# A change to a kernel

A Trainium2 kernel in raw Bass. Each change is traced through the code before it is run; then its result is given, and at the end why.

## The inputs

From the reference program:

~~~python
D_MODEL = 1024
BATCH = 1
SEQ = 256
DEPTH = 2
CHUNK = 64
N_MIXERS = 2
HEAD_SIZE = 64
N_HEADS = D_MODEL // HEAD_SIZE
D_FF = 4 * D_MODEL
CONV_WIDTH = 3
D_DECAY_LORA = 64
D_AAA_LORA = 64
D_MV_LORA = 32
D_GATE_LORA = 160
N_CONV_LAYERS = (DEPTH + 1) // 2
N_RWKV_LAYERS = DEPTH // 2
N_VRES = max(N_RWKV_LAYERS - 1, 0)
N_MOD = 6
NORM_EPS = 1e-6
GN_EPS = 64e-5
Q_BLOCK = 128
HEAD_DIM = 64
A_HEADS = D_MODEL // HEAD_DIM
A_KV_HEADS = 4
IDX_HEADS = 8
IDX_DIM = 64
TOPK_MAX = 256
B_HEADS = D_MODEL // HEAD_DIM
D_FF_2 = 4 * D_MODEL
ROPE_THETA = 10000.0
EPS = 1e-6
N_A = DEPTH // 2
N_B = DEPTH - N_A
A_Q = A_HEADS * HEAD_DIM
A_KV = A_KV_HEADS * HEAD_DIM
A_QI = IDX_HEADS * IDX_DIM
A_IN = A_Q + 2 * A_KV + A_QI + IDX_DIM + IDX_HEADS
A_SPLITS = [A_Q, A_Q + A_KV, A_Q + 2 * A_KV, A_Q + 2 * A_KV + A_QI, A_Q + 2 * A_KV + A_QI + IDX_DIM]
B_QK = B_HEADS * HEAD_DIM
B_KV_IN = 2 * B_QK + B_HEADS
_drawn_inputs = setup_inputs
def setup_inputs(seed=0):
    out = dict(first_inputs(seed))
    for name, value in second_inputs(seed + 1).items():
        if name != "x":
            out[name + "_2"] = value
    return out
def setup_inputs(seed=0):
    import zlib
    import numpy as np
    out = dict(_drawn_inputs(seed))
    spreads = {}
    factors = {'rw_w1': 6.603,
     'rw_w2': 5.769,
     'rw_a0': 2.797,
     'rw_a1': 3.127,
     'rw_a2': 2.884,
     'rw_ln_w': 2.964,
     'rw_ln_b': 4.306,
     'g_kv_2': 29.45,
     'g_attn_b_2': 28.976,
     'g_mlp_2': 4.816,
     'g_final_2': 30.468}
    for name, (base, spread) in spreads.items():
        noise = np.random.default_rng([zlib.crc32(name.encode()), seed]).standard_normal(out[name].shape)
        drawn = base * np.exp(spread * noise) if base else spread * noise
        out[name] = __import__('jax').numpy.asarray(drawn.astype(out[name].dtype))
    for name, factor in factors.items():
        out[name] = (out[name] * factor).astype(out[name].dtype)
    return out
~~~

## The kernel

This version passes the check below. Parts that the changes do not touch are left out, as marked.

~~~python
from contextlib import ExitStack
import concourse.bass as bass
import numpy as np
from concourse import mybir
ALU = mybir.AluOpType
ACT = mybir.ActivationFunctionType
F32 = mybir.dt.float32
F32R = mybir.dt.float32r
AX_X = mybir.AxisListType.X
P = 128
SEQ = 256
D = 1024
KT = D // P
QT = SEQ // P
FF = 4 * D
GROUPS = FF // D
HD = 64
HEADS = D // HD
# ... lines 19 to 23 left out
UPD = D // UC
# ... lines 25 to 39 left out
CONST_PARTS = ((("ident", P), ("mean", P), ("ones", P), ("rot", P)),
# ... lines 41 to 50 left out
def constant_table():
# ... lines 52 to 57 left out
    put("ident", np.eye(P))
    put("mean", np.full((P, P), 1.0 / D))
# ... lines 60 to 84 left out
def build(nc, A, out):
    with ExitStack() as ctx:
# ... lines 87 to 97 left out
        def at(name, shape, off, dt=F32):
            return nc.alloc_sbuf_tensor_at(name, shape, dt, offset=off)
# ... lines 100 to 102 left out
        FMB = 4 * KT * SEQ
# ... lines 104 to 109 left out
        x = new("x", [P, QT, D])
        act_off = [here(FMB) for _ in range(4)]
        h_hi, h_lo, z_hi, z_lo = (at(n, FM, o, F32R) for n, o in zip(("h_hi", "h_lo", "z_hi", "z_lo"), act_off))
        tmp_off = top[0]
        tmp = new("tmp", FM)
        sq_off = top[0]
        sq = new("sq", FM)
        r_off = [here(FMB) for _ in range(6)]
# ... lines 118 to 136 left out
        ident, mean_w, ones_w, head_ones, head_mean, rot_w = (c_(n) for n in ("ident", "mean", "ones", "head_ones", "head_mean", "rot"))
        level_t = c_("level_t").rearrange("p (j q) -> p j q", j=6)
        eye = c_("eye")
        admit, causal = c_("admit"), c_("causal")
        PACK = P + SEQ
# ... lines 142 to 148 stand in the diff
        gated_f = at("gated_f", [P, 2, HALF], tmp_off + 4096)
        gate_rows = [at(f"gate_row{i}", [P, D], o) for i, o in enumerate((sq_off + 4096, scr_off + 20 * 1024, sq_off + 4096, r_off[0]))]
        final_row, out_row = at("final_row", [P, D], r_off[0] + 4096), at("out_row", [P, D], r_off[0])
# ... lines 152 to 158 stand in the diff
        PADT = SEQ + 2
        u_pad = at("u_pad", [P, KT, PADT], scr_off)
        conv_y = at("conv_y", [P, 2, SEQ], scr_off + 8320)
        zf = [at(f"zf{i}", [P, 2, SEQ], scr_off + 12 * 1024 + 2048 * i) for i in range(2)]
        relu_b = [at(f"relu{i}", [P, 2, SEQ], scr_off + 16 * 1024 + 2048 * i) for i in range(2)]
        RW = [at(f"rw{i}", FM, r_off[i]) for i in range(6)]
        rw_r, rw_k, rw_v, rw_c, rw_a, rw_kk = RW
        lora1 = at("lora1", [P, KT, RD + RA + RG], scr_off)
        lora_w2 = at("lora_w2", [P, D], scr_off + 9216)
        lora_a2 = lora_w2
        lora_g2a = at("lora_g2a", [P, D], scr_off + 14336)
        lora_g2b = at("lora_g2b", [32, D], scr_off + 18432)
        lora_h = at("lora_h", [P, 4, SEQ], scr_off + 22528)
        lora1_mu = at("lora1_mu", [P, KT, RD + RA + RG], r_off[3])
        LORA_COLS = ((0, RD, 1), (RD, RD + RA, 4), (RD + RA, RD + RA + RG, 5))
        mixf = at("mixf", [P, 4, SEQ], r_off[5])
        ka_mix, ss_inv = at("ka_mix", FM, act_off[2]), at("ss_inv", FM, act_off[3])
# ... lines 176 to 182 left out
        def pair_new(name, shape, dt=F32):
            off = act_off[0] + next_at[0]
# ... lines 185 to 204 left out
        q_fm = at("q_fm", FM, r_off[0])
        kA_fm = at("kA_fm", [P, 2, SEQ], r_off[1])
        k_dup = at("k_dup", [P, KV_HEADS, SEQ], r_off[1] + 2048)
        qi_fm = at("qi_fm", [P, 4, SEQ], r_off[2])
        ki_fm = at("ki_fm", [P, 1, SEQ], r_off[2] + 4096)
        vA_tok = at("vA_tok", [P, QT, 256], r_off[2] + 5120)
        kB_fm = at("kB_fm", FM, r_off[1])
        vB_tok = at("vB_tok", [P, QT, D], r_off[2])
        rope_in = [at(f"rope_in{i}", [P, 2, SEQ], r_off[3] + 2048 * i) for i in range(2)]
        rope_c = at("rope_c", [P, 2, SEQ], r_off[3] + 4096)
        sel_bias = at("sel_bias", [P, PACK], r_off[3] + 6144)
        score = at("score", [P, PACK], r_off[4])
        score_r = [at(f"score_r{i}", [P, 2, SEQ], r_off[4] + 2048 + 2048 * i) for i in range(2)]
        top8 = at("top8", [P, QT, 8], r_off[4] + 6144)
        wi_tok = at("wi_tok", [P, QT, IDX_HEADS], r_off[4] + 6208)
        cum_k = at("cum_k", [P, HEADS, SEQ], r_off[3])
# ... lines 221 to 228 left out
        pair_logit = [at(f"pair_logit{i}", [P, 2, PACK], r_off[5] + 3072 * i) for i in range(2)]
# ... lines 230 to 232 left out
        out_tok = at("out_tok", [P, QT, D], scr_off)
        assert top[0] <= nc.sbuf_usable_end, (top[0], nc.sbuf_usable_end)
        acc = [ctx.enter_context(nc.psum_tensor(f"acc{i}", [P, 2, SEQ], F32)) for i in range(4)]
        un = [ctx.enter_context(nc.psum_tensor(f"un{i}", [P, 2, SEQ], F32)) for i in range(2)]
        stat_ps = ctx.enter_context(nc.psum_tensor("stat_ps", [P, 2, SEQ], F32))
        misc = ctx.enter_context(nc.psum_tensor("misc", [P, 2, SEQ], F32))
        GN_GROUPS = ((0, 2), (2, 4), (4, 6), (6, 8))
        gn_bank, bonus_bank = acc, (un[0], un[1], un[0], un[1])
# ... lines 241 to 253 left out
        def cols(w, c0, n=UC, r0=0):
            return [(0, n, w[r0:r0 + D, c0:c0 + n].rearrange("(t p) n -> p t n", p=P))]
# ... lines 256 to 271 left out
        def add_mlp(w1, w2):
            first = len(units)
            for g in range(GROUPS):
                for j in range(UPD):
                    add(cols(w1, g * D + j * UC))
                add_wide(w2, g * D)
            return first
        w_in_a, w_kv = A["w_in_a_2"][0], A["w_kv_b_2"]
        U_CONV_IN = add_dense(A["conv_w_in"][0], 3 * D)
        U_CONV_OUT = add_wide(A["conv_w_out"][0])
        U_MLP = [add_mlp(A["mlp_w1"][0], A["mlp_w2"][0])]
        U_RWK = add_dense(A["rw_w_rkv"][0, 1], D)
        U_RWR = add_dense(A["rw_w_rkv"][0, 0], D)
        U_RWV = add_dense(A["rw_w_rkv"][0, 2], D)
        U_RWO = add_wide(A["rw_w_o"][0])
        U_MLP.append(add_mlp(A["mlp_w1"][1], A["mlp_w2"][1]))
        A_K, A_V, A_QI, A_KI = D, D + 256, D + 512, D + 1024
# ... lines 289 to 299 left out
        U_F = add([(0, HEADS, cols(w_kv, 2 * D, HEADS)[0][2]), (HEADS, 32, cols(w_kv, 0, 32 - HEADS)[0][2])])
        U_QB = add_dense(A["w_q_b_2"][0], D)
        for j in range(UPD):
            add(cols(w_kv, j * UC))
            add(cols(w_kv, D + j * UC))
# ... lines 305 to 319 left out
        V_MLP = [13]
        V_RKV = V_MLP[0] + 16
        V_MLP.append(V_RKV + 12)
        V_A = V_MLP[1] + 16
        V_MLP.append(V_A + 9)
        V_B = V_MLP[2] + 16
        V_MLP.append(V_B + 13)
# ... lines 327 to 330 left out
        N_CONV, N_MLP0, N_RW, N_MLP1, N_FIN1, N_A, N_MLP2, N_B, N_MLP3, N_OUT = range(10)
        N_MLP = [N_MLP0, N_MLP1, N_MLP2, N_MLP3]
        H_BASE = {N_CONV: 0, N_MLP0: 8, N_MLP1: 16, N_A: 24, N_MLP2: 32, N_B: 40, N_MLP3: 56}
# ... lines 334 to 343 left out
        TURNED = (N_CONV, N_MLP0, N_RW, N_MLP1, N_A, N_MLP2, N_B, N_MLP3)
        def xs_of(n):
            return xs_rw if n == N_RW else xs_sq
# ... lines 347 to 358 left out
        def raw_tile(t):
            return (acc[0], acc[1], stat_ps, misc)[t][:, 0, :] if t < 4 else acc[2 + t % 2][:, (t - 4) // 2, :]
        def turned_tile(t):
            return acc[t % 4][:, t // 4, :]
        ADA_SETS = 12
        ADA_PIECES = 4
        N_ADA = ADA_SETS * ADA_PIECES
        ADA_FIRST = 8
# ... lines 367 to 369 left out
        def ada_landing(k):
            return (k - ADA_FIRST) // ADA_RING + 1
        def ada_src(k):
# ... lines 373 to 390 stand in the diff
            wkv_prepare += [("t1", j, 0), ("t1", j, 1), ("dx", j, 0), ("dx", j, 1)]
        WKV_CHAIN_AFTER = (0, 1, 2, 4, 6, 8, 10, 12, 14, 16, 18, 20)
# ... lines 393 to 403 left out
        def wkv_steps(slot):
            for step, j, q in WKV_STEPS:
                chain_step = step in ("rhs", "u", "sy")
                if 0 <= slot - chain_step < SLOTS:
                    yield step, slot - chain_step, j, q
        HEAD = (slice(0, HD), slice(HD, P))
        def pair_banks(p):
            return (acc[0], acc[1]) if p < PAIRS_BESIDE else (un[0], un[1])
        four_banks = (acc[3], acc[2], acc[3], un[0])
# ... lines 413 to 417 left out
        ada_first_landed = [sem(f"ada_first_landed{i}") for i in range(ADA_FIRST)]
        ada_landed = [sem(f"ada_landed{i}") for i in range(ADA_RING)]
        ada_used, ada_copied, ada_turned, ada_added = (sem(n) for n in ("ada_used", "ada_copied", "ada_turned", "ada_added"))
        const_mid_in = sem("const_mid_in")
        @block.sync
        def _(sp):
# ... lines 424 to 432 left out
            def load_piece(k):
                if k >= ADA_ONCE + ADA_RING:
                    sp.wait_ge(ada_used, k - ADA_RING + 1)
                sp.dma_start(ada_buf[ada_slot(k)][:], ada_src(k)).then_inc(ada_landed[ada_slot(k) - ADA_ONCE], 16)
            def row_of(vec):
                return A["vec_table"][vec:vec + KT].rearrange("t q -> (t q)").unsqueeze(0).to_broadcast([P, D])
            for k in range(ADA_FIRST):
                if k == ADA_FIRST - 1:
                    load_unit(0)
                sp.dma_start(ada_buf[ada_slot(k)][:], ada_src(k)).then_inc(ada_first_landed[k], 16)
            for u in range(1, NU):
                if u == U_MLP[0] + 8:
                    sp.dma_start(const[1][:], A["const_table"][:, CONST_AT[1]:CONST_AT[2]]).then_inc(sem("const_mid_in"), 16)
                    sp.wait_ge(sem("x_ready"), x_done(N_MLP0))
# ... lines 447 to 465 left out
                if u == NSTAGE - 1:
                    for k in range(ADA_FIRST, ADA_FIRST + ADA_RING):
                        load_piece(k)
                elif u > NSTAGE and u + 8 < N_ADA:
# ... lines 470 to 483 left out
        lora1_scaled, lora1_done, lora1_out, lora2_done, lora2_out = (sem(n) for n in ("lora1_scaled", "lora1_done", "lora1_out", "lora2_done", "lora2_out"))
# ... lines 485 to 503 left out
        def _(pool):
# ... lines 505 to 507 left out
            def link(ins):
                count[0] += 1
# ... lines 510 to 516 stand in the diff
            for m in range(KT):
                pool.wait_ge(mix_hi, m + 1)
                G.tensor_tensor(h_lo[:, m, :], mixf[:, m % 4, :], h_hi[:, m, :].bitcast(F32), ALU.subtract).then_inc(mix_lo, 1)
            pool.wait_ge(sem("rw_ready"), 1)
            pool.wait_ge(un_free, freed(V_RKV + 7))
# ... lines 522 to 601 left out
        def _(act):
# ... lines 603 to 639 left out
            def norm_root(n, a):
                act.wait_ge(ss_summed, QT * n + a + 1)
                A_(ss_log[:, a:a + 1], ss_all[:, a:a + 1], ACT.Ln, bias=eps_norm, scale=1.0 / D).then_inc(log_done, 1)
# ... lines 643 to 655 left out
            def last_splits(u, n):
                split(u + 2)
                split(u + 3)
# ... lines 659 to 664 stand in the diff
                    scale_high(n, a)
            def squares(n, k):
                square(sums_of(n), k)
                if n == N_A:
# ... lines 669 to 672 left out
                    A_(junk_f[:, k % 2, :], x_piece(xs_sq, a, h), ACT.Square, accum_out=ss_f[:, a, h:h + 1]).then_inc(sq_f_ready, 1)
            def both_roots(n):
                act.wait_ge(ss_summed, QT * n + QT)
                A_(ss_log, ss_all, ACT.Ln, bias=eps_norm, scale=1.0 / D).then_inc(log_done, QT)
                act.wait_ge(log_done, QT * n + QT)
                A_(root, ss_log, ACT.Exp, scale=-0.5).then_inc(root_ready, QT)
            def tiles_high(n, tiles, dst, gain_):
                for t in tiles:
                    act.wait_ge(turned, KT * TURNED.index(n) + (4 if t < 4 else 8))
                    if t >= 6:
                        act.wait_ge(h_lo_made, H_BASE[n] + h_lows(n, t - 2, dst is z_hi))
                    elif dst is z_hi:
# ... lines 685 to 711 left out
            def norm_split(n, gain_, shift, later=None):
# ... lines 713 to 721 left out
                if later is not None:
                    split(later)
            def row_copy(r, low, high):
                act.wait_ge(row_done, r + 1)
                A_(gate_rows[r][:, 0:HALF], flat(low), ACT.Copy)
                A_(gate_rows[r][:, HALF:D], flat(high), ACT.Copy).then_inc(row_out, 1)
# ... lines 728 to 730 left out
            def evac(u, v, dst, scale=1.0):
                act.wait_ge(unit_done, u + 1)
                A_(dst, un[v % 2][:], ACT.Copy, scale=scale).then_inc(un_free, 1)
            def mlp(m, n_next, gain_next=None):
                u, v, zc = U_MLP[m], V_MLP[m], Z_MLP[m]
                for g in range(GROUPS):
                    for j in range(UPD):
                        uu = u + 2 * UPD * g + j
                        act.wait_ge(unit_done, uu + 1)
                        A_(relu_b[j % 2][:], un[(v + j) % 2][:], ACT.Relu).then_inc(relu_ready, 1)
                        if j < UPD - 1:
                            split(uu + 2)
                            z_split(zc + UPD * g + j, j)
                        else:
# ... lines 745 to 754 stand in the diff
                                square(n, 2 * j)
                                square(n, 2 * j + 1)
                            elif j == 2:
                                both_roots(n)
# ... lines 759 to 766 stand in the diff
                        last_splits(u + 2 * UPD * g + UPD, n_next)
            def copy_set(s):
                if s is None:
                    return
                act.wait_ge(ada_used, ADA_PIECES * (s + 1))
                if s >= 2:
                    act.wait_ge(ada_turned, s - 1)
                A_(ada_row[s % 2][:], ada_sums(s)[:, s % 2, :], ACT.Copy).then_inc(ada_copied, 1)
# ... lines 775 to 778 left out
            copy_set(0)
            split(0)
            copy_set(1)
            norm_split(N_CONV, gain[:, 0, :], mods[0][:, 0:8])
            split(1)
            for j in range(12):
                if j < 8:
                    dst = (b_gate if j < 4 else tmp)[:, 2 * (j % 4):2 * (j % 4) + 2, :]
                    evac(U_CONV_IN + j, V_CONV + j, dst)
# ... lines 788 to 799 stand in the diff
                act.wait_ge(mix_ready, m + 1)
# ... lines 801 to 806 stand in the diff
            def wkv_build(s):
                if s:
# ... lines 809 to 812 left out
            def lora1_outs(n):
                act.wait_ge(lora1_done, 1)
                if n == 0:
                    A_(lora_h[0:RD, 0, :], stat_ps[0:RD, 0, :], ACT.Tanh).then_inc(lora1_out, 1)
                elif n == 1:
                    A_(lora_h[RD:RD + RA, 1, :], stat_ps[RD:RD + RA, 0, :], ACT.Copy).then_inc(lora1_out, 1)
                else:
                    A_(lora_h[:, 2, :], stat_ps[:, 1, :], ACT.Sigmoid).then_inc(lora1_out, 1)
                    A_(lora_h[0:RG - P, 3, :], misc[0:RG - P, 0, :], ACT.Sigmoid).then_inc(lora1_out, 1)
# ... lines 822 to 828 left out
            for j in range(12):
                dst = (rw_k, rw_r, rw_v)[j // 4]
                evac(U_RWK + j, V_RKV + j, dst[:, 2 * (j % 4):2 * (j % 4) + 2, :])
# ... lines 832 to 883 left out
            for slot in range(SLOTS + 1):
                for n, (step, s, j, q) in enumerate(wkv_steps(slot)):
                    if step == "gram":
                        act.wait_ge(g_done, 2 * s + q + 1)
                        act.wait_ge(xn_read, 2 * s + q + 1)
                        A_(v_tok[s % 2][:, q, :, :], half_bank(un[q], 1), ACT.Copy).then_inc(tok_out, 1)
                    elif step == "tok":
                        act.wait_ge(tok_done, 2 * s + q + 1)
                        A_(bk_tok[s % 2][:, q, :, :, :].rearrange("p b c s -> p (b c s)"), flat(un[q]), ACT.Copy).then_inc(tok_out, 1)
# ... lines 893 to 897 left out
                    elif step == "rhs":
                        act.wait_ge(rhs_done, CHUNKS * s + j + 1)
                        A_(wkv_rhs[:], two_pairs(stat_ps), ACT.Copy).then_inc(rhs_out, 1)
                    elif step == "u":
                        act.wait_ge(u_done, CHUNKS * s + j + 1)
                        A_(wkv_u[:], two_pairs(stat_ps, P), ACT.Copy).then_inc(u_out, 1)
                    for group in GROUP_ACT.get(n, ()) if slot == SLOTS else ():
# ... lines 905 to 919 left out
            row_copy(2, stat_ps, misc)
            last_splits(U_RWO, N_MLP1)
            norm_split(N_MLP1, gain[:, 3, :], mods[1][:, 24:32], U_MLP[1] + 1)
            row_copy(3, stat_ps, misc)
# ... lines 924 to 939 left out
            def pair_turned_out(b, p):
# ... lines 941 to 943 left out
                for o in range(2):
                    ins = A_(pair_turned[:, o, :, :], flat((stat_ps, misc)[o])[:, 0:3 * P].rearrange("p (c q) -> p c q", c=3), ACT.Copy)
# ... lines 946 to 949 left out
            def rope_load(u, v, r, n, scale=1.0, signal=None):
# ... lines 951 to 953 left out
                A_(rope_in[r % 2][:, 0:n, :], un[v % 2][:, 0:n, :], ACT.Copy, scale=scale).then_inc(signal or un_free, 1)
# ... lines 955 to 973 left out
            for a in range(QT):
                ins = A_(vA_tok[:, a, :], un[(V_A + 4) % 2][:, a, :], ACT.Copy, scale=rms_both[:, a:a + 1])
# ... lines 976 to 1015 left out
            def value_out(m):
# ... lines 1017 to 1020 left out
                for a in range(QT):
                    ins = A_(vB_tok[:, a, UC * j:UC * (j + 1)], un[(V_B + m) % 2][:, a, :], ACT.Copy, scale=rms[:, a:a + 1])
# ... lines 1023 to 1056 left out
        def _(dve):
# ... lines 1058 to 1079 left out
            def norm_rms(n, a):
# ... lines 1081 to 1084 left out
                link(V.tensor_scalar(ms_half[:, c], ss_all[:, c], -0.5 / D, -0.5 * NORM_EPS, ALU.mult, ALU.add))
# ... lines 1086 to 1105 left out
            def both_rms(n, dst):
                both_sums(n)
                dve.wait_ge(ss_summed, QT * n + QT)
                link(V.tensor_scalar(ms_half, ss_all, -0.5 / D, -0.5 * NORM_EPS, ALU.mult, ALU.add))
# ... lines 1110 to 1114 left out
            def tiles_low(n, tiles, hi, lo, gain_):
                for t in tiles:
                    dve.wait_ge(h_hi_made, H_BASE[n] + h_lows(n, t, hi is z_hi))
                    V.scalar_tensor_tensor(out=lo[:, t, :], in0=raw_tile(t), scalar=gain_[:, t:t + 1], in1=hi[:, t, :].bitcast(F32),
                                           op0=ALU.mult, op1=ALU.subtract).then_inc(h_lo_made, 1)
            def norm_split(n, gain_, shift, later=None):
# ... lines 1121 to 1130 left out
                if later is not None:
# ... lines 1132 to 1136 left out
            def residual(n, k, row, weight=None):
                a, h = pieces(n)[k]
                y, old = flat(acc[2 * h + a]), x_piece(x, a, h)
                if weight is not None:
                    V.scalar_tensor_tensor(out=old, in0=y, scalar=weight[:, a:a + 1], in1=old, op0=ALU.mult, op1=ALU.add).then_inc(x_ready, 1)
                    return
                if row is not None:
# ... lines 1144 to 1148 left out
            def last_residuals(u, n, row, between=None, weight=None):
# ... lines 1150 to 1154 left out
                if between is not None:
# ... lines 1156 to 1172 left out
            def input_piece(n, k, row, weight):
                s_ = sums_of(n)
                residual(s_, k, row, weight)
                if n == N_A:
# ... lines 1177 to 1180 left out
                    V.tensor_tensor(x_piece(xs_sq, a, h), x_piece(x, a, h), final_row[:, HALF * h:HALF * (h + 1)], ALU.mult).then_inc(scaled_made, 1)
            def last_deferred(u, n, gain_, row=None, weight=None):
# ... lines 1183 to 1208 left out
                if n == N_A:
# ... lines 1210 to 1214 left out
                    for a in range(QT):
                        V.tensor_scalar(x[:, a, :], xs_sq[:, a, :], rms_fin[:, a:a + 1], None, ALU.mult).then_inc(final_made, 1)
# ... lines 1217 to 1222 left out
            def mlp(m, n_next, row, gain_next=None):
                u, v, zc = U_MLP[m], V_MLP[m], Z_MLP[m]
                for g in range(GROUPS):
                    for j in range(UPD):
                        uu = u + 2 * UPD * g + j
                        k = zc + UPD * g + j
                        dve.wait_ge(relu_ready, 4 * GROUPS * m + UPD * g + j + 1)
                        V.scalar_tensor_tensor(out=zf[k % 2][:], in0=un[(v + j) % 2][:], scalar=0.0, in1=relu_b[j % 2][:],
# ... lines 1231 to 1236 left out
                        else:
                            split_half(uu + 2, 0)
# ... lines 1239 to 1245 stand in the diff
                            dve.wait_ge(square_ready, m - 1)
                    if g == GROUPS - 1:
# ... lines 1248 to 1251 left out
                            last_residuals(u + 2 * UPD * g + UPD, n_next, row, weight=weight)
                        continue
# ... lines 1254 to 1260 stand in the diff
            V.tensor_copy(vecT[:], flat(un[0])[:, 0:N_VEC]).then_inc(un_free, 1)
            dve.wait_ge(silu_e, 1)
# ... lines 1263 to 1267 left out
            def add_set(s):
                if s is None:
# ... lines 1270 to 1276 stand in the diff
                dve.wait_ge(ada_added, s + 1)
            def mod_gain(layer, sub):
# ... lines 1279 to 1283 left out
            add_set(0)
            add_set(1)
# ... lines 1286 to 1290 left out
            for j in range(12):
                if j < 8:
                    split(U_CONV_IN + j + 2)
                else:
# ... lines 1295 to 1298 left out
                    V.tensor_tensor(u_pad[:, t0:t0 + 2, 2:PADT], un[(V_CONV + j) % 2][:], tmp[:, t0:t0 + 2, :], ALU.mult).then_inc(un_free, 1)
# ... lines 1300 to 1307 left out
                                                         op0=ALU.mult, op1=ALU.add)
                        link(ins)
# ... lines 1310 to 1319 stand in the diff
            mlp(0, N_RW, 1)
            mod_gain(1, 0)
# ... lines 1322 to 1344 left out
            def mixes(m0, m1):
                for m in range(m0, m1 + 2):
                    if m < m1:
# ... lines 1348 to 1353 stand in the diff
            for j in range(12):
                if j == 4:
# ... lines 1356 to 1358 left out
                if j == 4:
                    dve.wait_ge(un_free, freed(V_RKV + 3))
# ... lines 1361 to 1405 left out
            def keep_y(s, c):
                dve.wait_ge(y_done, CHUNKS * s + c + 1)
                V.tensor_copy(y_wkv[:, 2 * s:2 * s + 2, CHUNK * c:CHUNK * (c + 1)], two_pairs(misc, P)).then_inc(y_out, 1)
            for slot in range(SLOTS + 1):
                for n, (step, s, j, q) in enumerate(wkv_steps(slot)):
                    xt, xn = inv_t[s % 2][:, q, :, :], inv_x[:, q, :, :]
                    if step == "gram":
                        dve.wait_ge(g_done, 2 * s + q + 1)
                        raw_n = acc[q][:, :, :].rearrange("p a s -> p (a s)").rearrange("p (c q) -> p c q", c=CHUNKS)
                        V.tensor_tensor(xn, half_bank(un[q], 0), bc4(c_("level_x"), CHUNKS), ALU.mult).then_inc(xn_read, 1)
# ... lines 1416 to 1431 left out
                    elif step == "sy":
                        c = j
                        if c < CHUNKS - 1:
# ... lines 1435 to 1441 left out
                            for m in range(2):
                                last, new_s = w_end[:, 2 * s + m, c:c + 1], two_pairs(misc)[:, m, :]
# ... lines 1444 to 1453 left out
                    for group in GROUP_DVE.get(n, ()) if slot == SLOTS else ():
# ... lines 1455 to 1471 left out
            def rope(r, n, dst, bank=misc):
# ... lines 1473 to 1510 left out
            for a in range(QT):
                ins = V.tensor_scalar(wi_tok[:, a, :], un[V_A % 2][:, 1, IDX_HEADS * a:IDX_HEADS * (a + 1)], rms_both[:, a:a + 1],
# ... lines 1513 to 1550 left out
            def rope_query(j):
                rope(ROPE_Q + j, 2, q_fm[:, 2 * j:2 * j + 2, :], un[(V_A + 5 + j) % 2])
# ... lines 1553 to 1579 left out
            V.tensor_tensor(f_z[:], un[V_B % 2][:, 0, :], root_row, ALU.mult).then_inc(un_free, 1)
# ... lines 1581 to 1591 left out
            def query_key_out(m):
                dve.wait_ge(unit_done, U_F + m + 1)
                dve.wait_ge(un_free, freed(V_B + m - 1))
                y, r = un[(V_B + m) % 2][:], bc4(root_row, 2)
# ... lines 1596 to 1600 left out
            for m in range(1, B_BESIDE - 1):
                query_key_out(m)
                split(U_F + m + 2)
                if m == 3:
                    dve.wait_ge(cumq_ready, 1)
                    link(V.tensor_copy(cum_q[:], misc[:, 0, 0:QT * HEADS].rearrange("p (a h) -> p a h", a=QT)))
# ... lines 1607 to 1626 left out
        def _(pe):
# ... lines 1628 to 1632 left out
            def free_bank(v):
                if v >= 2:
                    pe.wait_ge(un_free, freed(v - 2))
            def unit(u, bank, xs, ready=None, tokens=False, first=True, last=True, kts=range(KT)):
                xh, xl = xs
                wh, wl = w_hi[u % 2], w_lo[u % 2]
                for kt in kts:
                    if kt % (KT // 2) == 0:
                        pe.wait_ge(lo_made, 2 * u + kt // (KT // 2) + 1)
                    if ready is not None:
# ... lines 1643 to 1653 left out
            def wide_unit(u, j, ready=None, first=True, last=True, blocks=range(QT), rows=range(KT // 2)):
                h, k = j // 2, j % 2
                wh, wl = w_hi_wide[u % 2], w_lo_wide[u % 2]
                for a in blocks:
                    y, q = flat(acc[2 * h + a]), slice(P * a, P * a + P)
                    for i in rows:
                        kt = KT // 2 * k + i
                        if a == 0:
                            if i % 2 == 0:
                                pe.wait_ge(lo_made, 2 * u + i // 2 + 1)
                            if ready is not None:
# ... lines 1665 to 1672 left out
            def turn_tile(n, t, a):
                ins = nc.tensor.transpose(turned_tile(t)[:, P * a:P * a + P], xs_of(n)[:, a, P * t:P * t + P], ident)
# ... lines 1675 to 1694 left out
            def row_of_columns(r, columns, low, high):
                for t in range(KT):
                    ins = MM(flat((low, high)[t // 4])[:, P * (t % 4):P * (t % 4) + P], columns[:, t:t + 1].to_broadcast([P, P]), ident,
                             start=True, stop=True)
                ins.then_inc(row_done, 1)
            def keep_warm(v, n):
                free_bank(v)
                for _ in range(n):
                    MM(flat(un[v % 2]), ident, const[0][:, 0:2 * SEQ], start=True, stop=True)
            def turn_raw(n, tiles):
# ... lines 1705 to 1711 left out
                for t in tiles:
                    for a in range(QT):
                        ins = nc.tensor.transpose(raw_tile(t)[:, P * a:P * a + P], (xs_sq if n == N_A else x)[:, a, P * t:P * t + P], ident)
                    ins.then_inc(turned, 1)
            def root_to_row(columns):
                for a in range(QT):
                    ins = MM(flat(acc[0])[:, P * a:P * a + P], columns[:, a:a + 1].to_broadcast([P, P]), ident, start=True, stop=True)
                ins.then_inc(root_row_done, 1)
            def last_units(u, ready, first=True, turn=None):
                for j in range(UPD):
                    if j == UPD - 1 and turn is not None:
                        turn_raw(turn, range(4))
                    wide_unit(u + j, j, ready if j < 2 else None, first=first)
                    if u == U_CONV_OUT:
                        ada_piece(S_OUT + j)
# ... lines 1727 to 1739 left out
            def ada_products(k):
                s, q = k // ADA_PIECES, k % ADA_PIECES
                if k < ADA_FIRST:
                    pe.wait_ge(ada_first_landed[k], 16)
                else:
                    pe.wait_ge(ada_landed[ada_slot(k) - ADA_ONCE], 16 * ada_landing(k))
                if k == 0:
                    pe.wait_ge(rep_ready, 1)
                if q == 0 and s >= 2:
                    pe.wait_ge(ada_copied, s)
                for t in range(2):
                    for j in range(4):
                        ins = MM(ada_sums(s)[32 * j:32 * j + 32, s % 2, :], c_rep[:, 2 * q + t, :], ada_buf[ada_slot(k)][:, t, 2 * P * j:2 * P * (j + 1)],
                                 start=(q == 0 and t == 0), stop=(q == ADA_PIECES - 1 and t == 1), skip_group_check=True)
                ins.then_inc(ada_used, 1)
            def turn_set(s):
                pe.wait_ge(ada_copied, s + 1)
# ... lines 1757 to 1769 stand in the diff
                    for j in range(UPD):
                        free_bank(v + UPD * g + j)
                        unit(u + 2 * UPD * g + j, un[(v + j) % 2], (h_hi, h_lo), h_ready(n) if g == 0 and j == 0 else None)
# ... lines 1773 to 1779 stand in the diff
                        continue
                    for j in range(UPD):
                        wide_unit(u + 2 * UPD * g + UPD + j, j, z_ready(zc + UPD * g) if j < 2 else None, first=(g == 0), last=False)
                        if m == 0:
                            ada_piece(S_MLP + 2 * UPD * g + UPD + j)
            pe.wait_ge(const_in, 16)
            pe.wait_ge(vec_loaded, 16 * VEC_DMAS)
            flat0 = flat(un[0])
            for i, n in enumerate((P, P, N_VEC - 2 * P)):
                ins = nc.tensor.transpose(flat0[:, P * i:P * i + n], vec_in[0:n, i, :], ident[0:n, 0:n])
            ins.then_inc(tp_done, 1)
            turn_first(N_CONV)
            for k in range(ADA_FIRST):
                ada_products(k)
            turn_set(0)
            turn_set(1)
            for j in range(12):
                free_bank(V_CONV + j)
                unit(U_CONV_IN + j, un[(V_CONV + j) % 2], (h_hi, h_lo), h_ready(N_CONV) if j == 0 else None)
                ada_piece(S_CONV + j)
                if j == 8:
                    pe.wait_ge(ada_added, 3)
# ... lines 1802 to 1812 stand in the diff
                    pe.wait_ge(lora1_scaled, 3)
                pe.wait_ge(xx_ready, t + 1)
                turn_next(N_RW, t)
                for n, (out_, lo, hi) in enumerate(((stat_ps[:, 0, :], 0, P), (stat_ps[:, 1, :], P, 2 * P), (misc[0:RG - P, 0, :], 2 * P, RD + RA + RG))):
                    MM(out_, lora1[:, t, lo:hi], tmp[:, t, :], start=(t == 0 and n != 1), stop=False, skip_group_check=True)
# ... lines 1818 to 1823 stand in the diff
                    pe.wait_ge(lora1_out, 4)
                else:
# ... lines 1826 to 1832 left out
            def mix_done(m0):
                def ready(kt):
                    if m0 == 0:
                        lora1_products(kt)
                    pe.wait_ge(mix_lo, m0 + kt + 1)
# ... lines 1838 to 1843 stand in the diff
                    lora2_products(j - 1)
                if j == 6:
# ... lines 1846 to 1861 left out
            pe.wait_ge(un_free, freed(V_RKV + 11))
# ... lines 1863 to 1883 left out
            def last_of_y(i, c):
                for m in range(2):
                    ins = by_head(two_pairs(misc, P)[:, m, :], wkv_u[:, m, :], nb_t[i][:, m, c, CHUNK:2 * CHUNK], start=False)
                ins.then_inc(y_done, 1)
            for slot in range(SLOTS + 1):
                for n, (step, s, j, q) in enumerate(wkv_steps(slot)):
# ... lines 1890 to 1892 left out
                    if step == "gram":
# ... lines 1894 to 1898 left out
                        for c in range(CHUNKS):
                            by_head(half_bank(un[q], 0)[:, c, :], ar[i][:, q, c, 0:CHUNK], b_fm[:, q, c, :])
# ... lines 1901 to 1903 left out
                        for c in range(CHUNKS):
                            ins = by_head(half_bank(un[q], 1)[:, c, :], v[:, c, :], eye)
# ... lines 1906 to 1909 left out
                    elif step == "tok":
                        pe.wait_ge(tok_out, 4 * s + q + 1)
                        pe.wait_ge(inv_ready, 12 * s + q + 1)
                        for m, src in ((0, b_fm), (1, k_fm)):
                            for c in range(CHUNKS):
                                ins = by_head(half_bank(un[q], m)[:, c, :], src[:, q, c, :], eye)
# ... lines 1916 to 1932 left out
                    else:
                        c, k = j, CHUNKS * s + j
                        before = state[(c - 1) % 2]
                        rhs_, u_, s_, y_ = two_pairs(stat_ps), two_pairs(stat_ps, P), two_pairs(misc), two_pairs(misc, P)
# ... lines 1937 to 1973 left out
                    for group in GROUP_PE.get(n, ()) if slot == SLOTS else ():
# ... lines 1975 to 1978 left out
            row_of_columns(2, mods[1][:, 16:24], stat_ps, misc)
            last_units(U_RWO, z_ready(Z_RW))
            keep_warm(V_MLP[1], 1)
            pe.wait_ge(row_out, 3)
            row_of_columns(3, mods[1][:, 40:48], stat_ps, misc)
            turn_first(N_MLP1)
            mlp(1, N_MLP1)
            def rot(r, n, v):
# ... lines 1987 to 1989 left out
                MM(misc[:, 0:n, :], rot_w, rope_in[r % 2][:, 0:n, :], start=True, stop=True).then_inc(rot_done, 1)
# ... lines 1991 to 1998 left out
            def pair_turns(b, p):
# ... lines 2000 to 2003 left out
                for o in range(2):
                    for n in range(PACK // P):
                        ins = nc.tensor.transpose(flat((stat_ps, misc)[o])[:, P * n:P * n + P], pair_probs[p % 2][:, o, P * n:P * n + P], ident)
# ... lines 2007 to 2024 left out
            bank = un[V_A % 2]
# ... lines 2026 to 2035 left out
            def a_unit(k, tokens=False):
                free_bank(V_A + k)
                unit(U_KI + k, un[(V_A + k) % 2], h_tiles, tokens=tokens)
# ... lines 2039 to 2048 left out
            def a_half(k, n, tokens=False):
                if n == 0:
                    free_bank(V_A + k)
                    if k >= 7:
                        pe.wait_ge(rope_done, ROPE_Q + k - 6)
                unit(U_KI + k, un[(V_A + k) % 2], h_tiles, tokens=tokens, kts=HALVES[n])
            def rot_query(j):
                v = V_A + 5 + j
                pe.wait_ge(un_free, freed(v))
                MM(un[v % 2][:], rot_w, rope_in[(ROPE_Q + j) % 2][:], start=True, stop=True).then_inc(rot_done, 1)
# ... lines 2059 to 2204 left out
~~~

## The check

Each version is built for the chip and then run in the instruction-level simulator with its race detector on. The run must end, and the outputs must be finite and agree with the reference within bounds. A version can fail by a data race, a semaphore race, a deadlock, NaN or inf, wrong values, a read of memory that it has not written, or a refusal by the build. The simulator fills memory that was never written with NaN and refuses most reads of bytes that still belong to an earlier tile. The race detector takes semaphore waits and drains, with what follows from them, as order. Queue order serves between TensorE's matmuls and transposes, except in the row-tile case below; on another engine it does not order a compute instruction's write after an earlier compute instruction's read, whatever the distance. It also counts as data races, when nothing orders them, two engines on one PSUM bank and 32-partition quadrant, reads included; two matmuls from different row tiles of one tiling mode into one bank and quadrant; and two Pool instructions in which different Q7 cores both read or both write the same 16 partitions, the cores being counted from each operand's start partition. A wait on an engine's compute instruction covers its earlier compute instructions. Most reads of SBUF or PSUM bytes last written under another tensor's name are refused, padding included.

## Change 1, to the kernel above

~~~diff
--- before.py
+++ after.py
@@ -142,7 +142,8 @@
         KEYS = (P, SEQ)
         QUERY = (slice(0, P), slice(P, PACK))
         HALF = D // 2
-        xs_sq, xs_rw = at("xs_sq", [P, QT, D], sq_off), at("xs_rw", [P, QT, D], r_off[2])
+        xs_sq = at("xs_sq", [P, QT, D], sq_off)
+        xs_rw = at("xs_rw", [P, QT, 2, D], act_off[2])[:, :, 0, :]
         junk_start, junk_later = at("junk_start", [P, 2, HALF], scr_off), at("junk_later", [P, 2, HALF], act_off[1])
         gated = at("gated", [P, 2, HALF], act_off[1] + 4096)
         junk_x, junk_f = at("junk_x", [P, 2, HALF], tmp_off), at("junk_f", [P, 2, HALF], r_off[1])
@@ -152,7 +153,7 @@
         vec_in = at("vec_in", [P, 3, P], scr_off + 8192)
         ada_off = act_off + [tmp_off] + r_off[0:5]
         ada_buf = [at(f"ada_buf{i}", [P, 2, D], o) for i, o in enumerate(ada_off)]
-        ada_row = [at(f"ada_row{i}", [P, 2 * P], r_off[5] + 1024 * i) for i in range(2)]
+        ada_row = [at(f"ada_row{i}", [P, 2 * P], r_off[5] + 4096 + 1024 * i) for i in range(2)]
         c_silu = small[:, 0:8]
         eps_norm, eps_group = small[:, 32:33], small[:, 33:34]
         b_gate = at("b_gate", FM, scr_off + 16 * 1024)
@@ -373,18 +374,24 @@
             s, q = k // ADA_PIECES, k % ADA_PIECES
             w = A["ada_w"][s // 6]
             return w[2 * P * q:2 * P * (q + 1), D * (s % 6):D * (s % 6 + 1)].rearrange("(t p) n -> p t n", p=P)
+        ADA_MLP_IN, ADA_RW_IN = (24, 25, 26), (44, 45, 46, 47)
         def ada_after(slot):
-            return ADA_FIRST + slot if ADA_FIRST + slot < N_ADA else None
-        def ada_set_copied_at(slot):
-            return slot // 4 + 2 if slot % 4 == 3 and slot // 4 + 2 < ADA_SETS else None
-        def ada_set_turned_at(slot):
-            return ada_set_copied_at(slot - 1) if slot else None
-        def ada_set_added_at(slot):
-            return ada_set_copied_at(slot - 2) if slot > 1 else None
+            if slot == 14:
+                return (22, 23)
+            if slot == 15:
+                return ()
+            if slot < 14:
+                return (8 + slot,)
+            return (11 + slot,) if slot <= 32 else ()
+        COPIED_AT = {3: 2, 7: 3, 11: 4, 14: 5, 16: 6, 20: 7, 24: 8, 28: 9, 32: 10}
+        TURNED_AT = {4: 2, 8: 3, 12: 4, 15: 5, 18: 6, 22: 7, 26: 8, 30: 9, 34: 10}
+        ADDED_AT = {5: 2, 9: 3, 13: 4, 17: 5, 19: 6, 23: 7, 27: 8, 31: 9, 35: 10}
+        LAST_SET = ADA_SETS - 1
         S_CONV, S_OUT, S_MLP = 0, 12, 16
         def ada_sums(s):
-            return un[0] if s == 1 else misc
-        ada_turns = stat_ps
+            return un[0] if s in (1, LAST_SET) else misc
+        def ada_turns(s):
+            return un[0][:, 0, :] if s == LAST_SET else stat_ps[:, s % 2, :]
         WKV_LEVELS = range(1, 6)
         wkv_prepare = [("gram", 0, 0), ("gram", 0, 1), ("tok", 0, 0), ("tok", 0, 1)]
         for j in WKV_LEVELS:
@@ -510,7 +517,7 @@
                 ins.then_inc(chain, 1)
                 pool.wait_ge(chain, count[0])
             pool.wait_ge(sem("lora1_loaded"), 16 * 3)
-            pool.wait_ge(ada_used, N_ADA)
+            pool.wait_ge(ada_used, ADA_RW_IN[0])
             for lo, hi, which in LORA_COLS:
                 mu = vecT[:, VEC_MU + 8 * which:VEC_MU + 8 * which + 8].unsqueeze(2).to_broadcast([P, KT, hi - lo])
                 G.tensor_tensor(lora1_mu[:, :, lo:hi], lora1[:, :, lo:hi], mu, ALU.mult).then_inc(lora1_scaled, 1)
@@ -659,6 +666,8 @@
                 square(n, 0)
                 square(n, 1)
                 split(u + 4)
+                if n == N_MLP0:
+                    copy_set(COPIED_AT[S_OUT + 2])
                 for a in range(QT):
                     square(n, 2 + a)
                     norm_root(n, a)
@@ -745,10 +754,10 @@
                             split_half(uu + 2, 0)
                             z_split(zc + UPD * g + j, j)
                             split_half(uu + 2, 1)
-                            if m == 0:
-                                copy_set(ada_set_copied_at(S_MLP + 2 * UPD * g + j))
-                                if g == GROUPS - 1:
-                                    row_copy(1, stat_ps, misc)
+                            if m == 0 and g == GROUPS - 1:
+                                row_copy(1, stat_ps, misc)
+                        if m == 0:
+                            copy_set(COPIED_AT.get(S_MLP + 2 * UPD * g + j))
                         if g == 0 and m >= 2:
                             n = N_MLP[m]
                             if j < 2:
@@ -759,8 +768,8 @@
                     if g < GROUPS - 1:
                         for j in range(UPD):
                             split(u + 2 * UPD * g + UPD + j + 2)
-                        if m == 0:
-                            copy_set(ada_set_copied_at(S_MLP + 2 * UPD * g + 2 * UPD - 1))
+                            if m == 0:
+                                copy_set(COPIED_AT.get(S_MLP + 2 * UPD * g + UPD + j))
                     elif n_next in DEFERRED:
                         last_deferred(u + 2 * UPD * g + UPD, n_next, gain_next)
                     else:
@@ -788,12 +797,11 @@
                 split(U_CONV_IN + j + 2)
                 if j >= 8:
                     z_split(Z_CONV + j - 8, j - 8)
-                copy_set(ada_set_copied_at(S_CONV + j))
+                copy_set(COPIED_AT.get(S_CONV + j))
                 if j == 8:
                     row_copy(0, acc[0], acc[1])
             last_splits(U_CONV_OUT, N_MLP0)
             norm_split(N_MLP0, gain[:, 1, :], mods[0][:, 24:32], U_MLP[0] + 1)
-            copy_set(ada_set_copied_at(S_OUT + UPD - 1))
             mlp(0, N_RW)
             mix_dst = (h_hi, z_hi, h_hi)
             def mix_split(m):
@@ -801,6 +809,8 @@
                 A_(mix_dst[m // KT][:, m % KT, :], mixf[:, m % 4, :], ACT.Copy).then_inc(mix_hi, 1)
             for m in range(KT):
                 mix_split(m)
+                if m == 1:
+                    copy_set(LAST_SET)
             split(U_RWK + 1)
             for m in range(KT, 2 * KT):
                 mix_split(m)
@@ -1239,7 +1249,7 @@
                             z_split(k, j)
                             split_half(uu + 2, 1)
                         if m == 0:
-                            add_set(ada_set_added_at(S_MLP + 2 * UPD * g + j))
+                            add_set(ADDED_AT.get(S_MLP + 2 * UPD * g + j))
                         if g == 0 and j == 2 and m >= 2:
                             both_rms(N_MLP[m], rms)
                             V.tensor_tensor(rms_square, rms, rms, ALU.mult).then_inc(square_ready, 1)
@@ -1254,7 +1264,7 @@
                     for j in range(UPD):
                         split(u + 2 * UPD * g + UPD + j + 2)
                         if m == 0:
-                            add_set(ada_set_added_at(S_MLP + 2 * UPD * g + UPD + j))
+                            add_set(ADDED_AT.get(S_MLP + 2 * UPD * g + UPD + j))
             V.memset(eps_norm, NORM_EPS)
             V.memset(eps_group, GN_EPS)
             dve.wait_ge(tp_done, 1)
@@ -1270,7 +1280,7 @@
                     return
                 dve.wait_ge(ada_turned, s + 1)
                 by_block = lambda m: m.rearrange("p (j b) -> p j b", b=2)
-                turned_set = ada_turns[:, s % 2, :].rearrange("p (b j r) -> p j b r", b=2, r=32)[:, :, :, 0]
+                turned_set = ada_turns(s).rearrange("p (b j r) -> p j b r", b=2, r=32)[:, :, :, 0]
                 c0 = 8 * (s % 6)
                 V.tensor_tensor(by_block(mods[s // 6][:, c0:c0 + 8]), turned_set, by_block(vecT[:, VEC_ADA_B + 8 * s:VEC_ADA_B + 8 * s + 8]),
                                 ALU.add).then_inc(ada_added, 1)
@@ -1310,10 +1320,10 @@
                     V.tensor_tensor(zf[(Z_CONV + k) % 2][:], conv_y[:], b_gate[:, t0:t0 + 2, :], ALU.mult).then_inc(zf_ready, 1)
                     split(U_CONV_IN + j + 2)
                     z_split(Z_CONV + k, k)
-                add_set(ada_set_added_at(S_CONV + j))
+                add_set(ADDED_AT.get(S_CONV + j))
             def last_gain():
                 for j in range(UPD):
-                    add_set(ada_set_added_at(S_OUT + j))
+                    add_set(ADDED_AT.get(S_OUT + j))
                 mod_gain(0, 1)
             last_residuals(U_CONV_OUT, N_MLP0, 0, last_gain)
             norm_split(N_MLP0, gain[:, 1, :], mods[0][:, 24:32], U_MLP[0] + 1)
@@ -1348,6 +1358,7 @@
                         mix_in(m)
                     if m - 2 >= m0:
                         mix_low(m - 2)
+            add_set(LAST_SET)
             mod_gain(1, 1)
             V.tensor_scalar(neg_ka, vecT[:, VEC_KA:VEC_KA + KT], -1.0, None, ALU.mult)
             mixes(KT, 2 * KT)
@@ -1757,13 +1768,13 @@
                 if s:
                     pe.wait_ge(ada_added, s)
                 for b in range(2):
-                    ins = nc.tensor.transpose(ada_turns[:, s % 2, P * b:P * b + P], ada_row[s % 2][:, P * b:P * b + P], ident)
+                    ins = nc.tensor.transpose(ada_turns(s)[:, P * b:P * b + P], ada_row[s % 2][:, P * b:P * b + P], ident)
                 ins.then_inc(ada_turned, 1)
             def ada_piece(slot):
-                if ada_after(slot) is not None:
-                    ada_products(ada_after(slot))
-                if ada_set_turned_at(slot) is not None:
-                    turn_set(ada_set_turned_at(slot))
+                for k in ada_after(slot):
+                    ada_products(k)
+                if slot in TURNED_AT:
+                    turn_set(TURNED_AT[slot])
             def mlp(m, n):
                 u, v, zc = U_MLP[m], V_MLP[m], Z_MLP[m]
                 for g in range(GROUPS):
@@ -1773,7 +1784,7 @@
                         if m == 0:
                             ada_piece(S_MLP + 2 * UPD * g + j)
                     if m == 0 and g == GROUPS - 1:
-                        pe.wait_ge(ada_added, ADA_SETS)
+                        pe.wait_ge(ada_added, LAST_SET)
                         row_of_columns(1, mods[0][:, 40:48], stat_ps, misc)
                     if g == GROUPS - 1:
                         last_units(u + 2 * UPD * g + UPD, z_ready(zc + UPD * g), first=False, turn={1: N_A, 2: N_B}.get(m))
@@ -1802,11 +1813,15 @@
                     row_of_columns(0, mods[0][:, 16:24], acc[0], acc[1])
             pe.wait_ge(row_out, 1)
             last_units(U_CONV_OUT, z_ready(Z_CONV))
-            keep_warm(V_MLP[0], 3)
+            for k in ADA_MLP_IN[:2]:
+                ada_products(k)
             turn_first(N_MLP0)
+            ada_products(ADA_MLP_IN[2])
             mlp(0, N_MLP0)
             pe.wait_ge(row_out, 2)
-            keep_warm(V_RKV, 3)
+            free_bank(V_RKV + 1)
+            for k in ADA_RW_IN:
+                ada_products(k)
             turn_first(N_RW)
             def lora1_products(t):
                 if t == 0:
@@ -1818,6 +1833,8 @@
                     ins = MM(out_, lora1_mu[:, t, lo:hi], sq[:, t, :], start=False, stop=(t == KT - 1), skip_group_check=True)
                 if t == KT - 1:
                     ins.then_inc(lora1_done, 1)
+                if t == 3:
+                    turn_set(LAST_SET)
             def lora2_products(half):
                 if half == 0:
                     pe.wait_ge(lora_loaded, 16 * 4)
@@ -1838,6 +1855,8 @@
                 return ready
             for j in range(12):
                 free_bank(V_RKV + j)
+                if j == 1:
+                    pe.wait_ge(ada_added, ADA_SETS)
                 unit(U_RWK + j, un[(V_RKV + j) % 2], ((h_hi, h_lo), (z_hi, z_lo), (h_hi, h_lo))[j // 4],
                      mix_done(KT * (j // 4)) if j % 4 == 0 else None)
                 if 1 <= j <= 2:
~~~

### Trace

1. The diff, hunk by hunk.
 - `xs_rw` moves from `r_off[2]` to `act_off[2]`, as half of a `[P, QT, 2, D]` tensor.
 - `ada_row` moves from `r_off[5]` to `r_off[5] + 4096`.
 - `ada_after` and the copied, turned and added tables are rescheduled. `ada_sums` and `ada_turns` put set 11 in `un[0]`.
 - The Pool wait before `lora1_mu` falls from `N_ADA` (48) to `ADA_RW_IN[0]` (44).
 - ACT: `copy_set` calls move, with set 5 among the squares and set 11 after `mix_split(1)`.
 - DVE: `add_set` uses the table, with set 11 after the first mixes.
 - PE: `turn_set` uses the function form, and `ada_piece` loops over a tuple.
 - PE: the row-1 wait falls from 12 to 11. `keep_warm` is replaced by pieces 24 to 26 and 44 to 47.
 - PE: `turn_set(11)` comes at t = 3, and j == 1 waits for `ada_added` 12.

2. Does each piece run once, in order? Slots 0..13 give 8..21, slot 14 gives 22 and 23, and slot 15 gives nothing. Then come 24, 25, 26, slot 16 gives 27, slot 32 gives 43, and 44..47 follow. All 48 are used in order, so the `ada_used` counts keep their meaning.

3. Can the loads keep up? `ada_buf` has 10 entries. `load_piece` waits only from `k >= ADA_ONCE + ADA_RING`. The four activation regions and `tmp` are reused early while the five `r_off` regions form the ring, so `ADA_ONCE` = 5 and `ADA_RING` = 5. The first ring load covers 8..12, and the later condition `u > NSTAGE and u + 8 < N_ADA` fits piece u+8 at unit u with `NSTAGE` = 4. Slot 32 needs piece 43, loaded near u = 35, whose staging needs only about unit 31 split. Piece 43 waits for `ada_used` 39, reached at slot 27 (piece 38). Piece 26 at u = 18 waits for 22, reached at slot 13. No cycle shows; the rest of the SP loop is left out.

4. Set timing. Set 5 is pieces 20..23, complete at slot 14, and is copied at table slot 14, which ACT now reaches inside the norm squares. Set 6 is 24..27, complete at slot 16 and copied at 16. Set 10 is 40..43, complete at slot 32, turned at 34 and added at 35. The row-1 wait for 11 added sets is met before g = 3's rows, and row 1 needs only set 5 of layer 0. This closes.

5. Set 11 in `un[0]`. `V_RKV` = 13 + 16 = 29, so `free_bank(30)` waits for visit 28, the previous user of `un[0]`. Products go to `un[0][:, 1, :]`; ACT copies after `ada_used` 48; `turn_set(11)` waits for `ada_copied` 12 and writes `un[0][:, 0, :]`; DVE reads it after `ada_turned` 12. Unit j = 0 uses `un[1]`, and j = 1, which uses `un[0]`, waits for `ada_added` 12. PE turns at `lora1_products(3)`, inside unit j = 0, and DVE's add needs only that turn. Nothing loops, and the bank is handed on properly.

6. `ada_row` against `mixf`. `mixf` is `[P, 4, SEQ]`, 4 × 256 × 4 = 4096 bytes at `r_off[5]`. `ada_row` starts at +4096 and ends at +6144. They are disjoint, which set 11's copy among the mixes requires.

7. `xs_rw`. It occupies `act_off[2]` +0..4095 and +8192..12287, the first four tiles of `z_hi` and of `z_lo`. Each `[:, a, :]` of it is made from the finished `x[:, a, :]`, whose last residual depends on the last wide units that read `z`. PE turns it before the second mix group writes `z_hi`. The exact DVE waits are in left-out lines, and no printed line contradicts them.

8. Which ring buffers are live when Pool is released at 44? By the ring, piece k ≥ 5 takes slot 5 + (k − 5) mod 5. Piece 43 gives 38 mod 5 = 3, slot 8, `r_off[3]`. Piece 44 gives 39 mod 5 = 4, slot 9, `r_off[4]`. Pieces 45, 46 and 47 give `r_off[0]`, `r_off[1]` and `r_off[2]`. So after 44 uses `r_off[3]` is free, but `r_off[4]` holds or awaits piece 44. Line `ada_slot` itself is left out; `ada_off` and the load bounds fix this mapping.

9. How large is `lora1_mu`? It is `[P, KT, RD + RA + RG]` at `r_off[3]`. The reference gives 64 + 64 + 160 = 288. The kernel agrees: `misc[0:RG - P, ...]` pairs with columns `2 * P` to `RD + RA + RG`, and `lora_w2` starts exactly 9216 bytes after `lora1`. The size is 8 × 288 × 4 = 9216 bytes. `FMB` is 4 × 8 × 256 = 8192 bytes, and `r_off` is allocated by consecutive `here(FMB)` calls. `lora1_mu` therefore runs 1024 bytes into `r_off[4]`: the t = 7 row spans 8064 to 9215.

10. Who else uses those 1024 bytes? `ada_buf[9]` is `[P, 2, D]` at `r_off[4]`, and its first 256 floats are columns 0..255 of row block t = 0. The SP DMA for piece 44 waits for `ada_used` 40 and is issued near u = 36. PE reads it in `for k in ADA_RW_IN: ada_products(k)`, after the whole of `mlp(0, N_MLP0)`. The `j = 0` matmul of `ada_products(44)` takes `ada_buf[9][:, 0, 0:256]`, exactly those bytes.

11. Does anything order Pool's write after that? Pool waits for `lora1_loaded` 48 and `ada_used` 44. The 44th increment is piece 43's, at slot 32. It follows neither the landing of piece 44 (which posts `ada_landed[4]`) nor PE's read (which posts `ada_used` 45). The `lora1` loads complete on their own semaphore, and the Trainium skill's DMA page, "Two DMAs through the same engine are not ordered", says the ordering a kernel author has is the completion semaphore. Could `lora1_loaded` come so late that it orders all? Even a late arrival gives no edge from piece 44's DMA or from PE's later read. The previous `ada_used` 48 supplied both edges. Pool's lines just before the quoted waits are left out; the printed reduction to 44 would gain nothing if they waited for all 48.

12. Outcome of the overlap. Pool's `G.tensor_tensor(lora1_mu[:, :, lo:hi], ...)` writes bytes under an unordered DMA write and an unordered PE read. If Pool came first and the DMA second, `lora1_mu` would be lost; if second, piece 44 would be. In the latter case the PE read would also meet bytes of another name, but the unordered pair of writes precedes that read.

13. Weighing. The schedule tables, the `un[0]` handover and the `ada_row` move hold. The lowered Pool wait frees only `r_off[3]`, while the tensor it guards spills 1024 bytes into piece 44's buffer. The forecast is a data race between Pool's `lora1_mu` write and the DMA into, or PE read of, `ada_buf[9]`. A refused stale read is the second possibility, met later.

Verdict before the run: it fails with a data race (chance of passing: 6 in 100).

### Result

The version failed with a data race.

~~~text
RaceCondition: Single-core race (core 0)
WRITE(lora1_mu_120) without proper synchronization with prior op WRITE(ada_buf9_99) that updates ada_landed4 to 128, but this WRITE only waited on ada_landed4 >= 112. The prior op is SDMA packets on HWDGE queue of SP (qSPDynamicHW) engines 0,1,2,3,4,5,6,7,8,9,10,11,12,13,14,15 (#89 on engine 0).
Prior Instruction I-346 :  SP DMACopy wait:S[ada_used]>=40 out=[dt.float32@ada_buf9_99_set:[[2048, 128], [1024, 2], [1, 1024]]] in=[dt.float32@in_ada_w_set+6296576:[[6144, 128], [786432, 2], [1, 1024]]] queue=qSPDynamicHW mode=Copy oob_is_err=True cce_op=AluOpType.bypass single_packet=False ant_dge_precooked=True  update:S[ada_landed4]+=16
Current Instruction I-686 :  PL TensorTensor wait:S[ada_used]>=44 out=[dt.float32@lora1_mu_120_set:[[2304, 128], [288, 8], [1, 64]]] in=[dt.float32@lora1_115_set:[[2304, 128], [288, 8], [1, 64]], dt.float32@vecT_67_set+160:[[320, 128], [1, 8], [0, 64]]] op=AluOpType.mult  update:S[lora1_scaled]++1
~~~

## Trying a fix

Steps 8 to 12 found this: I-686 is Pool's first `lora1_mu` product, released at `ada_used` 44; I-346 is piece 44's load into `ada_buf[9]`, which raises `ada_landed4` to 128. Pool must wait for count 45, which follows that landing and PE's read.

~~~diff
--- before.py
+++ after.py
@@ -518,5 +518,5 @@
                 pool.wait_ge(chain, count[0])
             pool.wait_ge(sem("lora1_loaded"), 16 * 3)
-            pool.wait_ge(ada_used, ADA_RW_IN[0])
+            pool.wait_ge(ada_used, ADA_RW_IN[0] + 1)
             for lo, hi, which in LORA_COLS:
                 mu = vecT[:, VEC_MU + 8 * which:VEC_MU + 8 * which + 8].unsqueeze(2).to_broadcast([P, KT, hi - lo])
~~~

Count 45 comes after PE's wait for piece 44 and its last read of it, so both pairs on the shared 1024 bytes are ordered. Pieces 45 to 47 lie in `r_off[0]` to `r_off[2]`, clear of `lora1_mu`. PE runs piece 44 before any wait on `lora1_scaled`, so no cycle arises. The risk left is a second fault around `xs_rw` or set 11 in `un[0]`, where several DVE waits are not printed. Chance of passing: 84 in 100.

The patched version passed the check.

The run confirms that count 45 orders Pool's `lora1_mu` writes after piece 44's landing and PE's read, and that no second fault shows; the patched version was not run on a chip. The patch cures the fault and adds no more order than it needs. Pool gives up the start between slot 32, where count 44 is reached, and PE's use of piece 44 after `mlp(0, N_MLP0)`. It may still run beside pieces 45 to 47.

## Why change 1 failed

A count may release a compute instruction that writes a shared region only when it, together with that engine's other waits and any explicit drain, follows the landing and the last read of the shared bytes of every buffer which that writer's bytes touch. For the landing this rests on the DMA page of the Trainium skill: the order lies in a DMA's own completion semaphore.

Before the change, the wait for `N_ADA` covered both the landing and PE's use of piece 44.

A chip could be harmed by the failing version. Its wait for 44 does not hold Pool until PE's `ada_products(44)`, which comes only after `mlp(0, N_MLP0)`, so Pool could overwrite the piece before it is read. The chip case was not run.

The trace in hindsight. Steps 8 to 11 decided it, and they hold: the ring mapping, the size of `lora1_mu`, the shared bytes and the missing edge from piece 44.

Steps 3 and 8 inferred `ADA_ONCE` = 5 and `ADA_RING` = 5, whose lines are left out, from `ada_off` and the load bounds; the semaphore and its count in the message agree. Step 11 reasoned about Pool's unseen earlier lines, and the message shows that they did not supply the missing order. Step 7 left the waits around `xs_rw` to unseen DVE lines; the patched version keeps that placement and passes. The PE read that steps 10 to 12 add as a second conflict is real in the code but is not named by the message; the patched wait orders it too.

To carry over. When a wait on a ring of buffers is lowered so that a tensor may overwrite them, compute the tensor's full byte extent against the slot size, and check that the lowered count, with the writer's other waits and any explicit drain, covers both the landing and the last read of every slot it touches.
